# A change to a kernel

A Trainium2 kernel in Tile for eight cores. Each change is traced through the code before it is run; then its result is given, and at the end why.

## The inputs

From the reference program:

~~~python
D_MODEL = 1024
BATCH = 1
SEQ = 512
DEPTH = 2
DEC_BATCH = 1
DEC_SEQ = 256
PAST_LEN = 128
ATT_HEADS = 4
ATT_QK_DIM = 64
ATT_V_DIM = 128
ATT_WIDTH = ATT_HEADS * ATT_V_DIM
LSTM_HEADS = 4
LSTM_QK_DIM = 64
LSTM_V_DIM = 128
LSTM_WIDTH = LSTM_HEADS * LSTM_V_DIM
MIX_WIDTH = ATT_WIDTH + LSTM_WIDTH
N_GATES = 4 * LSTM_HEADS
COL_WIDTHS = (ATT_HEADS * 2 * ATT_QK_DIM,
              ATT_HEADS * 2 * ATT_QK_DIM,
              ATT_WIDTH,
              LSTM_HEADS * LSTM_QK_DIM,
              LSTM_HEADS * LSTM_QK_DIM,
              LSTM_WIDTH,
              LSTM_WIDTH,
              N_GATES)
IN_WIDTH = 512 + 512 + 512 + 256 + 256 + 512 + 512 + 16
V_COLS = ((1024, 1536), (2048, 2560))
D_FF = 2816
CONV_WIDTH = 3
Q_BLOCK = 128
CHUNK = 128
ALPHA = (2 * DEPTH) ** 0.25
BETA = (8 * DEPTH) ** -0.25
EPS = 1e-5
kernel_name = "hybrid_diffattn_mlstm_encoder"
_drawn_inputs = setup_float32
def setup_float32(seed: int = 0) -> dict:
    key = jax.random.key(0)
    ks = jax.random.split(key, 20)
    f32 = jnp.float32
    nrm = lambda k, shape: jax.random.normal(k, shape, f32)
    col = jnp.arange(IN_WIDTH)
    v_mask = ((col >= V_COLS[0][0]) & (col < V_COLS[0][1])) | ((col >= V_COLS[1][0]) & (col < V_COLS[1][1]))
    col_scale = jnp.where(v_mask, BETA, 1.0).astype(f32)
    w_in = nrm(ks[2], (DEPTH, D_MODEL, IN_WIDTH)) * (D_MODEL ** -0.5) * col_scale
    f_off = jnp.linspace(3.0, 6.0, LSTM_HEADS, dtype=f32)
    zero_h = jnp.zeros((LSTM_HEADS,), f32)
    gate_off = jnp.concatenate([zero_h, f_off, zero_h, f_off])
    gate_bias = gate_off + 0.1 * nrm(ks[3], (DEPTH, N_GATES))
    return {
        "x_prompt": nrm(ks[0], (BATCH, SEQ, D_MODEL)),
        "x_sample": nrm(ks[1], (DEC_BATCH, DEC_SEQ, D_MODEL)),
        "w_in": w_in,
        "gate_bias": gate_bias,
        "lam_q1": 0.1 * nrm(ks[4], (DEPTH, ATT_QK_DIM)),
        "lam_k1": 0.1 * nrm(ks[5], (DEPTH, ATT_QK_DIM)),
        "lam_q2": 0.1 * nrm(ks[6], (DEPTH, ATT_QK_DIM)),
        "lam_k2": 0.1 * nrm(ks[7], (DEPTH, ATT_QK_DIM)),
        "att_norm_g": 1.0 + 0.02 * nrm(ks[8], (DEPTH, ATT_WIDTH)),
        "lstm_norm_g": 1.0 + 0.02 * nrm(ks[9], (DEPTH, LSTM_WIDTH)),
        "w_out": nrm(ks[10], (DEPTH, MIX_WIDTH, D_MODEL)) * (MIX_WIDTH ** -0.5) * BETA,
        "ln1_g": 1.0 + 0.02 * nrm(ks[11], (DEPTH, D_MODEL)),
        "ln1_b": 0.02 * nrm(ks[12], (DEPTH, D_MODEL)),
        "w_gu": nrm(ks[13], (DEPTH, D_MODEL, 2 * D_FF)) * (D_MODEL ** -0.5) * BETA,
        "conv_w": nrm(ks[14], (DEPTH, CONV_WIDTH, D_FF)) * (CONV_WIDTH ** -0.5),
        "conv_b": 0.02 * nrm(ks[15], (DEPTH, D_FF)),
        "w_down": nrm(ks[16], (DEPTH, D_FF, D_MODEL)) * (D_FF ** -0.5) * BETA,
        "ln2_g": 1.0 + 0.02 * nrm(ks[17], (DEPTH, D_MODEL)),
        "ln2_b": 0.02 * nrm(ks[18], (DEPTH, D_MODEL)),
    }
def setup_float32(seed=0):
    import zlib
    import numpy as np
    out = dict(_drawn_inputs(seed))
    spreads = {}
    factors = {'lam_q1': 4.501,
     'lam_q2': 2.992,
     'lam_k2': 2.793,
     'att_norm_g': 8.0,
     'lstm_norm_g': 8.0,
     'conv_b': 8.0}
    for name, (base, spread) in spreads.items():
        noise = np.random.default_rng([zlib.crc32(name.encode()), seed]).standard_normal(out[name].shape)
        drawn = base * np.exp(spread * noise) if base else spread * noise
        out[name] = __import__('jax').numpy.asarray(drawn.astype(out[name].dtype))
    for name, factor in factors.items():
        out[name] = (out[name] * factor).astype(out[name].dtype)
    return out
def setup_inputs():
    return {k: jnp.asarray(v).astype(jnp.bfloat16) for k, v in setup_float32(0).items()}
~~~

## The kernel

This version passes the check below. Parts that the changes do not touch are left out, as marked.

~~~python
import math
import numpy as np
import concourse.bass as bass
from concourse import mybir
BF = mybir.dt.bfloat16
F32 = mybir.dt.float32
I32 = mybir.dt.int32
ACT = mybir.ActivationFunctionType
OP = mybir.AluOpType
AX = mybir.AxisListType
NCORES = 8
GROUPS = [list(range(NCORES))]
D = 1024
KD = 8
DEPTH = 2
FFC = 352
ALPHA = (2 * DEPTH) ** 0.25
EPS = 1e-5
NEG = -1.0e30
SEQS = {"A": 512, "B": 256}
FBLK = ((0, 128), (128, 128), (256, 96))
TOEP = 896
NSC = 48
def input_shard_spec():
    c8 = ("core_a", "core_b", "hbm")
    return {
        "conv_w": (None, None, c8),
        "conv_b": (None, c8),
    }
# ... lines 30 to 53 left out
def kernel(tc, ins, outs):
# ... lines 55 to 63 left out
    with ExitStack() as es:
        cst = es.enter_context(tc.sbuf_pool(name="cst", bufs=1))
        wp = es.enter_context(tc.sbuf_pool(name="wp", bufs=1))
        wd = es.enter_context(tc.sbuf_pool(name="wd", bufs=1))
        xp = es.enter_context(tc.sbuf_pool(name="xp", bufs=1))
        sp = es.enter_context(tc.sbuf_pool(name="sp", bufs=2))
        pp = es.enter_context(tc.psum_pool(name="pp", bufs=3))
        loads = []
        gate = dict(on=None)
        def load(out, in_, eng=None, chain=True, depth=4):
            ins_ = (eng or nc.sync).dma_start(out=out, in_=in_)
            if gate["on"] is not None:
                tc.add_manual_dep(
                    ins_.ins,
                    gate["on"].ins.name,
                    mybir.DependencyInfo(mybir.DependencyClass.Sync, mybir.DependencyReason.DATA),
                    reason="load after",
                )
                gate["on"] = None
            if chain:
                if len(loads) >= depth:
                    tc.add_manual_dep(
                        ins_.ins,
                        loads[-depth].ins.name,
                        mybir.DependencyInfo(mybir.DependencyClass.Sync, mybir.DependencyReason.DATA),
                        reason="pace the loads",
                    )
                loads.append(ins_)
            return ins_
        xin = {"A": ins["x_prompt"][0], "B": ins["x_sample"][0]}
        wt = {0: {}, 1: {}}
        def load_in(l, chain=True, between=None):
            w = ins["w_in"][l].rearrange("(k p) f -> p k f", p=128)
            wq = wp.tile([128, KD, 128], BF, name="wq")
            wk = wp.tile([128, KD, 128], BF, name="wk")
            wv = wp.tile([128, KD, 258], BF, name="wv")
            wg = wp.tile([128, KD, 16], BF, name="wg")
            load(wg[:], w[:, :, 3072:3088], chain=chain)
            if between:
                between()
            load(wv[:, :, 128:256], w[:, :, bass.ds(2048 + hid * 128, 128)], chain=chain)
            load(wv[:, :, 0:128], w[:, :, bass.ds(1024 + hid * 128, 128)], chain=chain)
            load(wk[:, :, 0:64], w[:, :, bass.ds(512 + pid * 64, 64)], chain=chain)
            load(wk[:, :, 64:128], w[:, :, bass.ds(1792 + hid * 64, 64)], chain=chain)
            load(wq[:, :, 0:64], w[:, :, bass.ds(pid * 64, 64)], chain=chain)
            load(wq[:, :, 64:128], w[:, :, bass.ds(1536 + hid * 64, 64)], chain=chain)
            wt[l].update(wq=wq, wk=wk, wv=wv, wg=wg)
        def load_lo(l):
            lo = wp.tile([128, KD, 512], BF, name="wlo")
            src = ins["w_in"][l].rearrange("(k p) f -> p k f", p=128)[:, :, 2560:3072]
            for q in range(2):
                load(lo[:, 4 * q : 4 * q + 4, :], src[:, 4 * q : 4 * q + 4, :])
            wt[l]["wlo"] = lo
        def load_out(l):
            wo = wp.tile([128, KD, D], BF, name="wo", tag="wo")
            src = ins["w_out"][l].rearrange("(k p) f -> p k f", p=128)
            for q in range(4):
                load(wo[:, 2 * q : 2 * q + 2, :], src[:, 2 * q : 2 * q + 2, :])
            wt[l]["wo"] = wo
        def load_gu(l):
            gu = wp.tile([128, KD, 2 * FFC], BF, name="wgu")
            src = ins["w_gu"][l].rearrange("(k p) f -> p k f", p=128)
            for q in range(2):
                load(gu[:, 4 * q : 4 * q + 4, 0:FFC], src[:, 4 * q : 4 * q + 4, bass.ds(pid * FFC, FFC)])
                load(gu[:, 4 * q : 4 * q + 4, FFC:], src[:, 4 * q : 4 * q + 4, bass.ds(2816 + pid * FFC, FFC)])
            wt[l]["wgu"] = gu
        def load_down(l):
            wdn = wd.tile([128, NCORES, 3, D], BF, name="wdn", tag="wdn")
            for r in range(NCORES):
                rows = ins["w_down"][l][r * FFC : (r + 1) * FFC]
                load(wdn[:, r, 0:2, :], rows[0:256].rearrange("(b p) f -> p b f", p=128))
                load(wdn[0:96, r, 2, :], rows[256:352])
            wt[l]["wdn"] = wdn
        window = dict(kind=None, ops=[], load=None)
        sets = {ACT.Exp: "natural_log_exp_and_others", ACT.Ln: "natural_log_exp_and_others", ACT.Gelu: "gelu_and_others"}
        def after(ins_, prev):
            tc.add_manual_dep(
                ins_.ins,
                prev.ins.name,
                mybir.DependencyInfo(mybir.DependencyClass.NoSync, mybir.DependencyReason.DATA),
                reason="activation table order",
            )
        def activation(out, in_, func, **kw):
            kind = sets[func]
            if window["kind"] != kind:
                ld = nc.scalar.preload_act_table_set(kind)
                for o in window["ops"]:
                    after(ld, o)
                window.update(kind=kind, ops=[], load=ld)
            ins_ = nc.scalar.activation(out, in_, func, **kw)
            after(ins_, window["load"])
            window["ops"].append(ins_)
            return ins_
        ident = cst.tile([128, 128], F32, name="ident")
        load(ident[:], ident_t[:, :], chain=False)
        xall = wd.tile([128, 6, D], BF, name="xall", tag="wdn")
        xnat = {"A": xall[:, 0:4], "B": xall[:, 4:6]}
        for b in range(2):
            load(xall[:, 4 + b], xin["B"][b * 128 : b * 128 + 128], eng=nc.scalar, chain=False)
        small = cst.tile([128, NSC], F32, name="small")
        gbias = cst.tile([128, 32], BF, name="gbias")
        def load_small():
            load(small[:], small_t[bass.ds(pid * 128, 128), :], chain=False)
            load(gbias[:], ins["gate_bias"].rearrange("l d -> (l d)").partition_broadcast(128), chain=False)
        load_in(0, chain=False, between=load_small)
        for b in range(4):
            load(xall[:, b], xin["A"][b * 128 : b * 128 + 128], chain=False)
        big = cst.tile([128, 2 * TOEP], F32, name="big")
        load(big[:], big_t[bass.ds(pid * 128, 128), :], chain=False)
        alibi = big[:, 0:TOEP]
        cmask = big[:, TOEP:]
        lamv = sp.tile([128, 4, 128], BF, name="lamv", tag="hgAt", bufs=1)
        for i, nm in enumerate(("lam_q1", "lam_k1", "lam_q2", "lam_k2")):
            load(lamv[:, i, :], ins[nm].rearrange("l d -> (l d)").partition_broadcast(128), chain=False)
        vec = sp.tile([12, D], BF, name="vec", tag="foB", bufs=1)
        nc.gpsimd.memset(vec[:], 0.0)
        for i, nm in enumerate(("ln1_g", "ln1_b", "ln2_g", "ln2_b")):
            load(vec[2 * i : 2 * i + 2, :], ins[nm][:, :], chain=False)
        load(vec[8:10, 0:512], ins["att_norm_g"][:, :], chain=False)
        load(vec[10:12, 0:512], ins["lstm_norm_g"][:, :], chain=False)
        cvec = cst.tile([8, FFC], BF, name="cvec")
        load(cvec[0:6, :], ins["conv_w"].rearrange("l j f -> (l j) f"), chain=False)
        load(cvec[6:8, :], ins["conv_b"][:, :], chain=False)
        load_lo(0)
        load_out(0)
        load_gu(0)
        identb = cst.tile([128, 128], BF, name="identb")
        nc.vector.tensor_copy(identb[:], ident[:])
        onesb_mean = cst.tile([128, 128], BF, name="onesb_mean")
        nc.vector.memset(onesb_mean[:], 1.0 / D)
        onesb_am = cst.tile([128, 128], BF, name="onesb_am")
        nc.vector.memset(onesb_am[:], -ALPHA / D)
        epst = cst.tile([128, 1], F32, name="epst")
        nc.vector.memset(epst[:], EPS)
        onesb_hd = cst.tile([128, 128], BF, name="onesb_hd")
        nc.vector.memset(onesb_hd[:], 1.0 / 128)
        onesb = cst.tile([128, 128], BF, name="onesb")
        nc.vector.memset(onesb[:], 1.0)
        ones6 = cst.tile([6, 128], F32, name="ones6")
        nc.vector.memset(ones6[:], 1.0)
        ones1 = cst.tile([128, 1], BF, name="ones1")
        nc.vector.memset(ones1[:], 1.0)
        alpha_id = cst.tile([128, 2, 128], BF, name="alpha_id")
        alpha_hi = float(np.float32(np.round(ALPHA * 128) / 128))
        nc.vector.tensor_scalar(out=alpha_id[:, 0, :], in0=ident[:], scalar1=alpha_hi, scalar2=None, op0=OP.mult)
        nc.vector.tensor_scalar(out=alpha_id[:, 1, :], in0=ident[:], scalar1=ALPHA - alpha_hi, scalar2=None, op0=OP.mult)
        fsend = {}
        for s in ("B", "A"):
            fsend[s] = cst.tile([128, NCORES, 3, SEQS[s] // NCORES], BF, name=f"fsend{s}")
            nc.gpsimd.memset(fsend[s][96:128, :, 2, :], 0.0)
        dsc = small[:, 0:1]
        dinv = small[:, 1:2]
        evy = {}
        xb = {}
        def x_transpose(s):
            evy[s] = sp.tile([128, KD, SEQS[s]], BF, name=f"evy{s}", bufs=1)
            for b in range(SEQS[s] // 128):
                tps = pp.tile([128, KD, 128], BF, name="tps", tag="mm")
                for k in range(KD):
                    nc.tensor.transpose(tps[:, k, :], xnat[s][:, b, k * 128 : (k + 1) * 128], identb[:])
                half = KD // 2
                nc.vector.tensor_copy(evy[s][:, 0:half, b * 128 : b * 128 + 128], tps[:, 0:half, :])
                nc.scalar.copy(evy[s][:, half:, b * 128 : b * 128 + 128], tps[:, half:, :])
                yield
            tl = SEQS[s] // NCORES
            xb[s] = sp.tile([128, KD, tl], BF, name=f"xb{s}")
            nc.gpsimd.tensor_copy(xb[s][:], evy[s][:, :, bass.ds(pidg * tl, tl)])
            yield
        gb = cst.tile([128, 2, 2], F32, name="gb")
        def gate_bias_cols():
            gtmp = cst.tile([128, 16], F32, name="gtmp")
            for l in range(DEPTH):
                for q in range(2):
                    nc.vector.tensor_tensor(
                        out=gtmp[:], in0=gbias[:, l * 16 : l * 16 + 16], in1=small[:, 2 + 16 * q : 18 + 16 * q], op=OP.mult
                    )
                    nc.vector.tensor_reduce(out=gb[:, l, q : q + 1], in_=gtmp[:], axis=AX.X, op=OP.add)
        vecT = cst.tile([128, KD, 12], F32, name="vecT")
        vecB = cst.tile([128, KD, 12], BF, name="vecB")
        convT = cst.tile([128, 3, 8], F32, name="convT")
        coef = cst.tile([128, 2], F32, name="coef")
        gain = cst.tile([128, 2, 2, 4], F32, name="gain")
        def lambdas():
            lprod = sp.tile([128, 2, 128], F32, name="lprod", tag="tf", bufs=4)
            nc.vector.tensor_tensor(out=lprod[:], in0=lamv[:, 0:4:2, :], in1=lamv[:, 1:4:2, :], op=OP.mult)
            lsum = cst.tile([128, 2, 2], F32, name="lsum")
            nc.vector.tensor_reduce(
                out=lsum[:], in_=lprod[:].rearrange("p a (l d) -> p a l d", l=2), axis=AX.X, op=OP.add
            )
            lexp = cst.tile([128, 2, 2], F32, name="lexp")
            activation(lexp[:], lsum[:], ACT.Exp)
            lam = cst.tile([128, 2], F32, name="lam")
            nc.vector.tensor_tensor(out=lam[:], in0=lexp[:, 0, :], in1=lexp[:, 1, :], op=OP.subtract)
            for l in range(DEPTH):
                li = 0.8 - 0.6 * math.exp(-0.3 * l)
                nc.vector.tensor_scalar(
                    out=coef[:, l : l + 1], in0=lam[:, l : l + 1], scalar1=li, scalar2=-1.0, op0=OP.add, op1=OP.mult
                )
                nc.vector.scalar_tensor_tensor(
                    out=coef[:, l : l + 1], in0=coef[:, l : l + 1], scalar=dsc, in1=dinv, op0=OP.mult, op1=OP.add
                )
        def channel_vectors():
            vps = pp.tile([128, KD, 12], BF, name="vps", tag="tp", bufs=1)
            for k in range(KD):
                nc.tensor.transpose(vps[:, k, :], vec[0:12, k * 128 : (k + 1) * 128], identb[0:12, 0:12])
            nc.vector.tensor_copy(vecT[:], vps[:])
            nc.vector.tensor_copy(vecB[:], vps[:])
            cps = pp.tile([128, 3, 8], BF, name="cps", tag="tp", bufs=1)
            for i, (o, n) in enumerate(FBLK):
                nc.tensor.transpose(cps[0:n, i, :], cvec[0:8, o : o + n], identb[0:8, 0:8])
            nc.vector.memset(convT[:], 0.0)
            nc.vector.tensor_copy(convT[:, 0:2, :], cps[:, 0:2, :])
            nc.vector.tensor_copy(convT[0:96, 2, :], cps[0:96, 2, :])
            for l in range(DEPTH):
                li = 0.8 - 0.6 * math.exp(-0.3 * l)
                nc.vector.tensor_scalar(
                    out=gain[:, l, 0, :], in0=vecT[:, 0:4, 8 + l], scalar1=1.0 - li, scalar2=None, op0=OP.mult
                )
                nc.vector.tensor_copy(gain[:, l, 1, :], vecT[:, 0:4, 10 + l])
        def gate_weights(l):
            w = wt[l]
            for q in range(2):
                t = sp.tile([128, KD, 16], F32, name="gwt", bufs=1)
                gw = nc.vector.tensor_tensor(
                    out=t[:],
                    in0=w["wg"][:],
                    in1=small[:, 2 + 16 * q : 18 + 16 * q].unsqueeze(1).to_broadcast([128, KD, 16]),
                    op=OP.mult,
                )
                if l:
                    after(gw, mark["fsend", l - 1, "A"])
                r = sp.tile([128, KD], F32, name="gwr", bufs=1)
                nc.vector.tensor_reduce(out=r[:], in_=t[:], axis=AX.X, op=OP.add)
                nc.vector.tensor_copy(w["wv"][:, :, 256 + q], r[:])
        state = {"A": {}, "B": {}}
        mark = {}
        def project(l, s):
            n = SEQS[s]
            nb = n // 128
            w = wt[l]
            ev = evy[s]
            G = sp.tile([128, 2, nb], F32, name=f"G{s}", bufs=1)
            v = sp.tile([128, nb, 256], BF, name=f"v{s}", bufs=1)
            state[s].update(v=v, G=G)
            for b in range(nb):
                ps = pp.tile([128, 512], F32, name=f"pv{s}", tag="mm")
                for k in range(KD):
                    mm = nc.tensor.matmul(
                        ps[:, 0:258], ev[:, k, b * 128 : b * 128 + 128], w["wv"][:, k, :], start=k == 0, stop=k == KD - 1
                    )
                    mark.setdefault(("in", l, s), mm)
                nc.scalar.copy(v[:, b, :], ps[:, 0:256])
                nc.vector.tensor_tensor(out=G[:, :, b], in0=ps[:, 256:258], in1=gb[:, l, :], op=OP.add)
                yield
            kT = sp.tile([128, n], BF, name=f"kT{s}", bufs=1)
            qT = sp.tile([128, n], BF, name=f"qT{s}", bufs=1)
            state[s].update(kT=kT, qT=qT)
            for dst, nm in ((kT, "wk"), (qT, "wq")):
                ps = pp.tile([128, 512], F32, name=f"p{nm}{s}", tag="mm")
                for k in range(KD):
                    nc.tensor.matmul(ps[:, 0:n], w[nm][:, k, :], ev[:, k, :], start=k == 0, stop=k == KD - 1)
                if nm == "wk":
                    nc.vector.tensor_copy(dst[:], ps[:, 0:n])
                else:
                    nc.scalar.mul(dst[:], ps[:, 0:n], 0.125)
                yield
        def gates(s):
            n = SEQS[s] // 128
            G = state[s]["G"]
            ab = sp.tile([128, n], F32, name=f"g_ab{s}", bufs=1)
            nc.scalar.activation(ab[:], G[:, 1, :], ACT.Abs)
            ex = sp.tile([128, n], F32, name=f"g_ex{s}", bufs=1)
            activation(ex[:], ab[:], ACT.Exp, scale=-1.0)
            ln = sp.tile([128, n], F32, name=f"g_ln{s}", bufs=1)
            activation(ln[:], ex[:], ACT.Ln, bias=1.0)
            lf = sp.tile([128, n], F32, name=f"g_lf{s}", bufs=1)
            nc.vector.scalar_tensor_tensor(out=lf[:], in0=G[:, 1, :], scalar=0.0, in1=ln[:], op0=OP.min, op1=OP.subtract)
            tp = pp.tile([n, 2, 128], F32, name=f"g_tp{s}", tag="sm", bufs=2)
# ... lines 342 to 344 left out
            row = sp.tile([n, 2, 128], F32, name=f"g_row{s}", bufs=1)
# ... lines 346 to 348 left out
            bf_ = sp.tile([n, 128], F32, name=f"g_bf{s}", bufs=1)
            nc.vector.tensor_tensor_scan(out=bf_[:], data0=ones6[0:n, :], data1=lfr, initial=0.0, op0=OP.mult, op1=OP.add)
            tot = bf_[:, 127:128]
            pre = pp.tile([n, 2], F32, name=f"g_pre{s}", tag="sm", bufs=2)
            nc.tensor.matmul(pre[:, 0:1], small[0:n, 34 : 34 + n], tot, start=True, stop=True)
            t1 = sp.tile([n, 128], F32, name=f"g_t1{s}", bufs=1)
# ... lines 355 to 357 left out
            B = sp.tile([n, 128], F32, name=f"g_B{s}", bufs=1)
            nc.vector.scalar_tensor_tensor(out=B[:], in0=bf_[:], scalar=pre[:, 0:1], in1=t1[:], op0=OP.add, op1=OP.add)
            u = sp.tile([n, 128], F32, name=f"g_u{s}", bufs=1)
            nc.vector.tensor_tensor(out=u[:], in0=igr, in1=B[:], op=OP.subtract)
            cf = sp.tile([n, 128], F32, name=f"g_cf{s}", bufs=1)
            nc.vector.tensor_tensor_scan(out=cf[:], data0=u[:], data1=u[:], initial=NEG, op0=OP.max, op1=OP.max)
            cb = sp.tile([n, 128], F32, name=f"g_cb{s}", bufs=1)
# ... lines 365 to 368 left out
            dg = sp.tile([n, n], F32, name=f"g_dg{s}", bufs=1)
            nc.vector.tensor_scalar(out=dg[:], in0=ident[0:n, 0:n], scalar1=cf[:, 127:128], scalar2=None, op0=OP.mult)
            bm = pp.tile([n, n], F32, name=f"g_bm{s}", tag="sm", bufs=2)
            nc.tensor.matmul(bm[:], ones6[0:n, 0:n], dg[:], start=True, stop=True)
            bmm = sp.tile([n, n], F32, name=f"g_bmm{s}", bufs=1)
            nc.vector.tensor_tensor(out=bmm[:], in0=bm[:], in1=small[0:n, 40 : 40 + n], op=OP.add)
            cpre = sp.tile([n, 1], F32, name=f"g_cpre{s}", bufs=1)
            nc.vector.tensor_reduce(out=cpre[:], in_=bmm[:], axis=AX.X, op=OP.max)
            yield
            df = sp.tile([n, 128], F32, name=f"g_df{s}", bufs=1)
            nc.vector.tensor_tensor(out=df[:], in0=cb[:], in1=cf[:], op=OP.subtract)
            nc.vector.scalar_tensor_tensor(out=df[:], in0=df[:], scalar=small[0:n, 0:1], in1=cf[:], op0=OP.mult, op1=OP.add)
            nc.vector.tensor_scalar(out=df[:], in0=df[:], scalar1=cpre[:], scalar2=-1.0, op0=OP.max, op1=OP.mult)
            rr = sp.tile([n, 2, 128], F32, name=f"g_rr{s}", bufs=1)
            nc.vector.tensor_tensor(out=rr[:, 0, :], in0=df[:], in1=B[:], op=OP.min)
            nc.vector.tensor_tensor(out=rr[:, 1, :], in0=rr[:, 0, :], in1=B[:], op=OP.subtract)
            yield
            up = pp.tile([128, 2, n], F32, name=f"g_up{s}", tag="sm", bufs=2)
            nc.tensor.matmul(up[:, 0, :], u[:], ident[0:n, 0:n], start=True, stop=True)
            nc.tensor.matmul(up[:, 1, :], rr[:, 1, :], ident[0:n, 0:n], start=True, stop=True)
            ucol = sp.tile([128, n], F32, name=f"g_ucol{s}", bufs=1)
            nc.vector.tensor_copy(ucol[:], up[:, 0, :])
            ecol = sp.tile([128, n], F32, name=f"g_ecol{s}", bufs=1)
            activation(ecol[:], up[:, 1, :], ACT.Exp)
            state[s].update(ucol=ucol, ecol=ecol, rr=rr)
            yield
        def mixers(l, s):
            n = SEQS[s]
            nb = n // 128
            tl = n // NCORES
            st = state[s]
            rr = st["rr"]
            send = sp.tile([128, NCORES, 2, tl], BF, name=f"msend{s}", bufs=1)
            rb = pp.tile([128, 512], F32, name="rb", tag="sc", bufs=2)
# ... lines 403 to 406 left out
            rbs = sp.tile([128, 512], F32, name="m_rbs", tag="mt", bufs=5)
            nc.scalar.copy(rbs[:, 0:n], rb[:, 0:n])
            mt = []
            for sb in range(nb):
                t = sp.tile([128, 512], F32, name="m_t", tag="mt", bufs=5)
# ... lines 412 to 414 left out
            pT = sp.tile([128, nb, n], BF, name=f"pT{s}", tag=f"pT{s}", bufs=1)
            sq = sp.tile([128, nb, n], BF, name=f"sq{s}", tag=f"sq{s}", bufs=1)
            pend = []
            def tail(qb, p, sm, pe, ps2):
                rc = sp.tile([128, 1], F32, name="a_rc")
                nc.vector.reciprocal(rc[:], sm[:])
                nc.vector.tensor_scalar(
                    out=p[:, 0:n], in0=p[:, 0:n], scalar1=rc[:], scalar2=coef[:, l : l + 1], op0=OP.mult, op1=OP.mult
                )
                tp = pp.tile([128, 4, 128], BF, name="a_tp", tag="tp", bufs=1)
                for kb in range(nb):
                    nc.tensor.transpose(tp[:, kb, :], p[:, kb * 128 : kb * 128 + 128], identb[:])
                nc.vector.tensor_tensor(out=sq[:, qb, :], in0=ps2[:, 0:n], in1=pe[:, 0:n], op=OP.mult)
                eng = nc.scalar.copy if qb % 2 == 0 else nc.vector.tensor_copy
                eng(pT[:, :, qb * 128 : qb * 128 + 128], tp[:, 0:nb, :])
            for qb in range(nb):
                o = 384 - 128 * qb
                blk = slice(qb * 128, qb * 128 + 128)
                ps = pp.tile([128, 512], F32, name="sc", tag="sc", bufs=2)
                nc.tensor.matmul(ps[:, 0:n], st["qT"][0:64, blk], st["kT"][0:64, :], start=True, stop=True)
                nt = sp.tile([128, 512], F32, name="a_nt", tag="tf", bufs=4)
                mx = sp.tile([128, 1], F32, name="a_mx")
# ... lines 437 to 440 left out
                p = sp.tile([128, 512], BF, name="a_p", bufs=2)
                sm = sp.tile([128, 1], F32, name="a_sm")
                activation(p[:, 0:n], nt[:, 0:n], ACT.Exp, scale=-1.0, bias=mx[:], accum_out=sm[:])
                pe = sp.tile([128, 512], F32, name="m_pe", tag="tf", bufs=4)
# ... lines 445 to 447 left out
                ps2 = pp.tile([128, 512], F32, name="kq", tag="sc", bufs=2)
# ... lines 449 to 453 left out
            den = pp.tile([128, 4], F32, name="den", tag="sm", bufs=2)
# ... lines 455 to 459 left out
            dd = sp.tile([128, 4], F32, name="m_dd")
            nc.scalar.activation(dd[:, 0:nb], den[:, 0:nb], ACT.Abs)
            num = pp.tile([128, 4, 128], F32, name="num", tag="mm")
# ... lines 463 to 469 left out
            hn = sp.tile([128, 4, 128], BF, name="m_hn", bufs=1)
            nc.vector.tensor_tensor(
                out=hn[:, 0:nb, :], in0=num[:, 0:nb, :], in1=dd[:, 0:nb].unsqueeze(2).to_broadcast([128, nb, 128]), op=OP.mult
            )
            ops = pp.tile([128, 512], F32, name="ops", tag="mm")
            for kb in range(nb):
                nc.tensor.matmul(ops[:, 0:n], st["v"][:, kb, 0:128], pT[:, kb, :], start=kb == 0, stop=kb == nb - 1)
            nc.scalar.copy(send[:, :, 0, :], ops[:, 0:n].rearrange("p (r t) -> p r t", t=tl))
            tp = pp.tile([128, 4, 128], BF, name="m_tp", tag="tp", bufs=1)
            for jb in range(nb):
                nc.tensor.transpose(tp[:, jb, :], hn[:, jb, :], identb[:])
            nc.vector.tensor_copy(send[:, :, 1, :], tp[:, 0:nb, :].rearrange("p b (r t) -> p (b r) t", t=tl))
            st["send"] = send
            yield
        def alltoall(dst, src):
            with tc.collective(replica_groups=GROUPS, shared_outs=[dst], sems=1) as cc:
                (recv,) = cc.sems
                inc = cc.remote_dma_broadcast_einops(dst, src, remote_sem=recv, rearrange="R p S f -> S p R f")
                cc.wait_inc(recv, inc, acquire=[dst], expected_ns=2000)
        def allgather(dst, src, pattern="R p f -> S p R f"):
            with tc.collective(replica_groups=GROUPS, shared_outs=[dst], sems=1) as cc:
                (recv,) = cc.sems
                inc = cc.remote_dma_broadcast_einops(dst, src, remote_sem=recv, repeat=pattern)
                cc.wait_inc(recv, inc, acquire=[dst], expected_ns=3000)
        def mix_exchange(s):
            tl = SEQS[s] // NCORES
            got = sp.tile([128, NCORES, 2, tl], BF, name=f"mgot{s}", bufs=1)
            alltoall(got[:].rearrange("p r a t -> p r (a t)"), state[s]["send"][:].rearrange("p r a t -> p r (a t)"))
            state[s]["got"] = got
        def ogate(l, s):
            tl = SEQS[s] // NCORES
            ps = pp.tile([128, 4, tl], F32, name="ogp", tag="mm")
            for h in range(4):
                for k in range(KD):
                    nc.tensor.matmul(
                        ps[:, h, :], wt[l]["wlo"][:, k, h * 128 : h * 128 + 128], xb[s][:, k, :], start=k == 0, stop=k == KD - 1
                    )
            e = sp.tile([128, 4, tl], F32, name=f"oe{s}", bufs=1)
            nc.vector.tensor_scalar(out=e[:], in0=ps[:], scalar1=-80.0, scalar2=None, op0=OP.max)
            activation(e[:], e[:], ACT.Exp, scale=-1.0)
            activation(e[:], e[:], ACT.Ln, bias=1.0)
            activation(e[:], e[:], ACT.Exp, scale=-1.0)
            gg = sp.tile([128, 4, tl], F32, name=f"gg{s}", bufs=1)
            nc.vector.tensor_tensor(
                out=gg[:], in0=e[:], in1=gain[:, l, 1, :].unsqueeze(2).to_broadcast([128, 4, tl]), op=OP.mult
            )
            state[s]["gg"] = gg
        def rsqrt(out, v):
            activation(v, v, ACT.Ln, bias=epst[:])
            activation(out, v, ACT.Exp, scale=-0.5)
        def residual(s):
            tl = SEQS[s] // NCORES
            mp = pp.tile([128, 2, 64], F32, name=f"xm{s}", tag="sm", bufs=2)
            for k in range(KD):
                nc.tensor.matmul(mp[:, 0, 0:tl], onesb_am[:], xb[s][:, k, :], start=k == 0, stop=k == KD - 1)
            nm = sp.tile([128, tl], BF, name=f"nm{s}", bufs=1)
            nc.vector.tensor_copy(nm[:], mp[:, 0, 0:tl])
            yp = pp.tile([128, KD, tl], F32, name="yp", tag="mm")
            state[s].update(yp=yp, nm=nm)
            residual_half(s, 0)
        def residual_half(s, h):
            tl = SEQS[s] // NCORES
            yp = state[s]["yp"]
            sl = slice(4 * h, 4 * h + 4)
            flat = yp[:, sl, :].rearrange("p k t -> p (k t)")
            xflat = xb[s][:, sl, :].rearrange("p k t -> p (k t)")
            nc.tensor.matmul(flat, alpha_id[:, 0, :], xflat, start=True, stop=False)
            nc.tensor.matmul(flat, alpha_id[:, 1, :], xflat, start=False, stop=False)
            nc.tensor.matmul(
                yp[:, sl, :], identb[:], state[s]["nm"][:].unsqueeze(1).to_broadcast([128, 4, tl]), start=False, stop=False
            )
        def half_done(s, h):
            st = state[s]
            tl = SEQS[s] // NCORES
            if h == 0:
                st["zb"] = sp.tile([128, KD, tl], BF, name=f"zb{s}", tag=f"w1{s}", bufs=1)
                st["zq"] = sp.tile([128, KD, tl], BF, name=f"zq{s}", tag=f"w2{s}", bufs=1)
            sl = slice(4 * h, 4 * h + 4)
            nc.scalar.activation(st["zq"][:, sl, :], st["yp"][:, sl, :], ACT.Square)
            nc.vector.tensor_copy(st["zb"][:, sl, :], st["yp"][:, sl, :])
        def layer_norm(l, which, s):
            tl = SEQS[s] // NCORES
            shp = [128, KD, tl]
            gi = (0 if which == 1 else 4) + l
            t = state[s]
            mp = pp.tile([128, 2, 64], F32, name=f"lnst{s}", tag="sm", bufs=2)
            for i, src in ((0, "zb"), (1, "zq")):
                for k in range(KD):
                    nc.tensor.matmul(mp[:, i, 0:tl], onesb_mean[:], t[src][:, k, :], start=k == 0, stop=k == KD - 1)
            mu = sp.tile([128, tl], BF, name=f"ln_mu{s}", bufs=1)
            nc.vector.tensor_copy(mu[:], mp[:, 0, 0:tl])
            m2 = sp.tile([128, tl], F32, name=f"ln_m2{s}", bufs=1)
            nc.vector.tensor_tensor(out=m2[:], in0=mu[:], in1=mu[:], op=OP.mult)
            va = sp.tile([128, tl], F32, name=f"ln_va{s}", bufs=1)
            nc.vector.tensor_tensor(out=va[:], in0=mp[:, 1, 0:tl], in1=m2[:], op=OP.subtract)
            nc.vector.tensor_scalar(out=va[:], in0=va[:], scalar1=0.0, scalar2=None, op0=OP.max)
            rs = sp.tile([128, tl], BF, name=f"ln_rs{s}", bufs=1)
            rsqrt(rs[:], va[:])
            zc = sp.tile(shp, BF, name=f"ln_zc{s}", tag=f"hg{s}t", bufs=1)
            nc.vector.tensor_tensor(out=zc[:], in0=t["zb"][:], in1=mu[:].unsqueeze(1).to_broadcast(shp), op=OP.subtract)
            zn = sp.tile(shp, BF, name=f"ln_zn{s}", tag=f"w3{s}", bufs=1)
            nc.vector.tensor_tensor(
                out=zn[:], in0=zc[:], in1=vecB[:, :, gi].unsqueeze(2).to_broadcast(shp), op=OP.mult
            )
            nc.vector.tensor_tensor(out=zc[:], in0=zn[:], in1=rs[:].unsqueeze(1).to_broadcast(shp), op=OP.mult)
            xo = sp.tile(shp, BF, name=f"xb{s}")
            nc.vector.tensor_tensor(
                out=xo[:], in0=zc[:], in1=vecB[:, :, gi + 2].unsqueeze(2).to_broadcast(shp), op=OP.add
            )
            xb[s] = xo
        def gather_x(s):
            ev = sp.tile([128, KD, SEQS[s]], BF, name=f"evy{s}", bufs=1)
            allgather(ev[:], xb[s][:], "R p k t -> S p k (R t)")
            evy[s] = ev
        def out_proj(l, s):
            tl = SEQS[s] // NCORES
            got = state[s]["got"]
            residual(s)
            yield
            gv = got[:].rearrange("p (h j) a t -> p h j (a t)", j=2)
            x = sp.tile([128, 4, 2 * tl], BF, name=f"hx{s}", tag=f"w1{s}", bufs=1)
            nc.vector.tensor_tensor(out=x[:], in0=gv[:, :, 0, :], in1=gv[:, :, 1, :], op=OP.add)
            sq = sp.tile([128, 4, 2 * tl], BF, name=f"hsq{s}", tag=f"w2{s}", bufs=1)
            nc.scalar.activation(sq[:], x[:], ACT.Square)
            nq = 8 * tl // 128
            ms = pp.tile([128, 4], F32, name="ms", tag="sm", bufs=2)
            sqf = sq[:].rearrange("p h t -> p (h t)")
            for q in range(nq):
                nc.tensor.matmul(ms[:, q : q + 1], sqf[:, q * 128 : q * 128 + 128], onesb_hd[:, 0:1], start=True, stop=True)
            xg = sp.tile([128, 4, 2 * tl], F32, name=f"hg{s}", tag=f"hg{s}t", bufs=1)
            nc.vector.tensor_tensor(
                out=xg[:, :, 0:tl], in0=x[:, :, 0:tl], in1=gain[:, l, 0, :].unsqueeze(2).to_broadcast([128, 4, tl]), op=OP.mult
            )
            rc = sp.tile([128, nq], F32, name=f"hrc{s}", bufs=1)
            activation(rc[:], ms[:, 0:nq], ACT.Ln, bias=epst[:])
            activation(rc[:], rc[:], ACT.Exp, scale=-0.5)
            r = pp.tile([128, 512], F32, name="hr", tag="mm")
            for q in range(nq):
                dg = sp.tile([128, 128], BF, name="h_dg", bufs=3)
                nc.vector.tensor_scalar(out=dg[:], in0=identb[:], scalar1=rc[:, q : q + 1], scalar2=None, op0=OP.mult)
                nc.tensor.matmul(r[:, q * 128 : q * 128 + 128], onesb[:], dg[:], start=True, stop=True)
            nc.vector.tensor_tensor(out=xg[:, :, tl:], in0=x[:, :, tl:], in1=state[s]["gg"][:], op=OP.mult)
            mx = sp.tile([128, 2, 4, tl], BF, name=f"mix{s}", tag=f"w3{s}", bufs=1)
            nc.vector.tensor_tensor(
                out=mx[:].rearrange("p a h t -> p h a t"),
                in0=xg[:].rearrange("p h (a t) -> p h a t", a=2),
                in1=r[:, 0 : 8 * tl].rearrange("p (h a t) -> p h a t", h=4, a=2),
                op=OP.mult,
            )
            yield
            yp = state[s]["yp"]
            mv = mx[:].rearrange("p a h t -> p (a h) t")
            for dk in range(KD):
                for k in range(KD):
                    nc.tensor.matmul(
                        yp[:, dk, :], wt[l]["wo"][:, k, dk * 128 : dk * 128 + 128], mv[:, k, :], start=False, stop=k == KD - 1 and dk % 4 == 3
                    )
                if dk % 4 == 3:
                    half_done(s, dk // 4)
                    if dk == 3:
                        residual_half(s, 1)
            yield
            layer_norm(l, 1, s)
            yield
        def ffn_up(l, s):
            n = SEQS[s]
            tl = n // NCORES
            ev = evy[s]
            w = wt[l]["wgu"]
            send = fsend[s]
            for i, (o, m) in enumerate(FBLK):
                gp = pp.tile([128, 512], F32, name="gp", tag="mm")
                for k in range(KD):
                    mm = nc.tensor.matmul(gp[0:m, 0:n], w[:, k, o : o + m], ev[:, k, :], start=k == 0, stop=k == KD - 1)
                    mark.setdefault(("up", l, s), mm)
                c = sp.tile([128, 512], F32, name="f_c", tag="tf", bufs=4)
                nc.scalar.activation(
                    c[0:m, 0:n], gp[0:m, 0:n], ACT.Identity,
                    scale=convT[0:m, i, 3 * l + 1 : 3 * l + 2], bias=convT[0:m, i, 6 + l : 7 + l],
                )
                nc.vector.scalar_tensor_tensor(
                    out=c[0:m, 1:n], in0=gp[0:m, 0 : n - 1], scalar=convT[0:m, i, 3 * l : 3 * l + 1], in1=c[0:m, 1:n],
                    op0=OP.mult, op1=OP.add,
                )
                nc.vector.scalar_tensor_tensor(
                    out=c[0:m, 0 : n - 1], in0=gp[0:m, 1:n], scalar=convT[0:m, i, 3 * l + 2 : 3 * l + 3], in1=c[0:m, 0 : n - 1],
                    op0=OP.mult, op1=OP.add,
                )
                g = sp.tile([128, 512], F32, name="f_g", tag="tf", bufs=4)
                activation(g[0:m, 0:n], c[0:m, 0:n], ACT.Gelu)
                yield
                upp = pp.tile([128, 512], F32, name="upp", tag="mm")
                for k in range(KD):
                    nc.tensor.matmul(
                        upp[0:m, 0:n], w[:, k, FFC + o : FFC + o + m], ev[:, k, :], start=k == 0, stop=k == KD - 1
                    )
                mark["fsend", l, s] = nc.vector.tensor_tensor(
                    out=send[0:m, :, i, :],
                    in0=upp[0:m, 0:n].rearrange("p (r t) -> p r t", t=tl),
                    in1=g[0:m, 0:n].rearrange("p (r t) -> p r t", t=tl),
                    op=OP.mult,
                )
                yield
        def ffn_exchange(s):
            got = sp.tile([128, NCORES, 3, SEQS[s] // NCORES], BF, name=f"fgot{s}", bufs=1)
            alltoall(got[:].rearrange("p r a t -> p r (a t)"), fsend[s][:].rearrange("p r a t -> p r (a t)"))
            state[s]["fgot"] = got
        def ffn_down(l, s):
            got = state[s]["fgot"]
            w = wt[l]["wdn"]
            residual(s)
            yp = state[s]["yp"]
            for dk in range(KD):
                i = 0
                for r in range(NCORES):
                    for b, (o, m) in enumerate(FBLK):
                        mm = nc.tensor.matmul(
                            yp[:, dk, :], w[0:m, r, b, dk * 128 : dk * 128 + 128], got[0:m, r, b, :],
                            start=False, stop=i == 3 * NCORES - 1 and dk % 4 == 3,
                        )
                        mark.setdefault(("down", l, s), mm)
                        i += 1
                if dk % 4 == 3:
                    half_done(s, dk // 4)
                    if dk == 3:
                        residual_half(s, 1)
                    yield
            layer_norm(l, 2, s)
            yield
        def finish(s):
            tl = SEQS[s] // NCORES
            op = pp.tile([64, KD, 128], BF, name="fop", tag="tp", bufs=1)
            for k in range(KD):
                nc.tensor.transpose(op[0:tl, k, :], xb[s][:, k, :], identb[:])
            o = sp.tile([tl, D], BF, name=f"fo{s}", tag="hgAt" if s == "A" else "foB", bufs=1)
            nc.vector.tensor_copy(o[:, 0:512], op[0:tl, 0:4].rearrange("t k d -> t (k d)"))
            nc.scalar.copy(o[:, 512:], op[0:tl, 4:].rearrange("t k d -> t (k d)"))
            pool, tag = (wp, "wo") if s == "B" else (wd, "wdn")
            al = pool.tile([tl, NCORES, D], BF, name=f"fall{s}", tag=tag)
            allgather(al[:], o[:])
            dst = outs[0 if s == "A" else 1][0].rearrange("(r t) d -> t r d", t=tl)
            nc.sync.dma_start(out=dst, in_=al[:])
        def run(g, n=1000):
            for _ in range(n):
                if next(g, "end") == "end":
                    return
        def weave(*plan):
            for g, n in plan:
                run(g, n)
        def chain(*gens):
            for g in gens:
                yield from g
        run(x_transpose("B"))
        gate_bias_cols()
        gate_weights(0)
        pB = project(0, "B")
        run(pB, 2)
        gB = gates("B")
        tA = x_transpose("A")
        weave((gB, 1), (pB, 1), (gB, 1), (pB, 1), (tA, 1), (gB, 1), (tA, 1), (gB, 1), (tA, 1))
        lambdas()
        weave((gB, 100), (tA, 100))
        load_down(0)
        pA = project(0, "A")
        for l in range(DEPTH):
            more = l + 1 < DEPTH
            mB = mixers(l, "B")
            gA = gates("A")
            mA = mixers(l, "A")
            run(pA, 4)
            run(gA, 3)
            run(pA)
            run(gA)
            run(mB)
            mix_exchange("B")
            if l == 0:
                channel_vectors()
            run(mA, 2)
            ogate(l, "B")
            ogate(l, "A")
            run(mA)
            mix_exchange("A")
            oB = out_proj(l, "B")
            oA = out_proj(l, "A")
            run(oB, 3)
            run(oA, 2)
            run(oB)
            gather_x("B")
            run(oA)
            gather_x("A")
            run(ffn_up(l, "B"))
            ffn_exchange("B")
            run(ffn_up(l, "A"))
            ffn_exchange("A")
            if more:
                gate["on"] = mark["up", l, "A"]
                load_in(l + 1)
                load_lo(l + 1)
                load_out(l + 1)
            dB = ffn_down(l, "B")
            dA = ffn_down(l, "A")
            run(dB)
            if more:
                gather_x("B")
            else:
                finish("B")
            run(dA)
            if more:
                gate["on"] = mark["down", l, "A"]
                load_gu(l + 1)
                gather_x("A")
                gate_weights(l + 1)
                run(project(l + 1, "B"))
                run(gates("B"))
                pA = project(l + 1, "A")
                run(pA, 1)
                gate["on"] = mark["in", l + 1, "A"]
                load_down(l + 1)
            else:
                finish("A")
~~~

## The check

Each version is built for the chip and then run in the instruction-level simulator with its race detector on. The run must end, and the outputs must be finite and agree with the reference within bounds. A version can fail by a data race, a semaphore race, a deadlock, NaN or inf, wrong values, a read of memory that it has not written, or a refusal by the build. The simulator fills memory that was never written with NaN and refuses most reads of bytes that still belong to an earlier tile. Tile gives a tile its slot at its first write; tiles of one tag take their slots in the order in which the code first writes them, while other ready work may be reordered; a deadlock over slots is found when the kernel is built. The race detector takes semaphore waits and drains, with what follows from them, as order. Queue order serves between TensorE's matmuls and transposes, except in the row-tile case below; on another engine it does not order a compute instruction's write after an earlier compute instruction's read, whatever the distance. It also counts as data races, when nothing orders them, two engines on one PSUM bank and 32-partition quadrant, reads included; two matmuls from different row tiles of one tiling mode into one bank and quadrant; and two Pool instructions in which different Q7 cores both read or both write the same 16 partitions, the cores being counted from each operand's start partition. A wait on an engine's compute instruction covers its earlier compute instructions. Most reads of SBUF or PSUM bytes last written under another tensor's name are refused, padding included.

## Change 1, to the kernel above

~~~diff
--- before.py
+++ after.py
@@ -158,16 +158,16 @@
         load(ident[:], ident_t[:, :], chain=False)
         xall = wd.tile([128, 6, D], BF, name="xall", tag="wdn")
         xnat = {"A": xall[:, 0:4], "B": xall[:, 4:6]}
-        for b in range(2):
-            load(xall[:, 4 + b], xin["B"][b * 128 : b * 128 + 128], eng=nc.scalar, chain=False)
+        for b in range(4):
+            load(xall[:, b], xin["A"][b * 128 : b * 128 + 128], eng=nc.scalar, chain=False)
         small = cst.tile([128, NSC], F32, name="small")
         gbias = cst.tile([128, 32], BF, name="gbias")
         def load_small():
             load(small[:], small_t[bass.ds(pid * 128, 128), :], chain=False)
             load(gbias[:], ins["gate_bias"].rearrange("l d -> (l d)").partition_broadcast(128), chain=False)
         load_in(0, chain=False, between=load_small)
-        for b in range(4):
-            load(xall[:, b], xin["A"][b * 128 : b * 128 + 128], chain=False)
+        for b in range(2):
+            load(xall[:, 4 + b], xin["B"][b * 128 : b * 128 + 128], chain=False)
         big = cst.tile([128, 2 * TOEP], F32, name="big")
         load(big[:], big_t[bass.ds(pid * 128, 128), :], chain=False)
         alibi = big[:, 0:TOEP]
@@ -481,20 +481,20 @@
             nc.vector.tensor_copy(send[:, :, 1, :], tp[:, 0:nb, :].rearrange("p b (r t) -> p (b r) t", t=tl))
             st["send"] = send
             yield
-        def alltoall(dst, src):
+        def alltoall(dst, src, ns):
             with tc.collective(replica_groups=GROUPS, shared_outs=[dst], sems=1) as cc:
                 (recv,) = cc.sems
                 inc = cc.remote_dma_broadcast_einops(dst, src, remote_sem=recv, rearrange="R p S f -> S p R f")
-                cc.wait_inc(recv, inc, acquire=[dst], expected_ns=2000)
-        def allgather(dst, src, pattern="R p f -> S p R f"):
+                cc.wait_inc(recv, inc, acquire=[dst], expected_ns=ns)
+        def allgather(dst, src, ns, pattern="R p f -> S p R f"):
             with tc.collective(replica_groups=GROUPS, shared_outs=[dst], sems=1) as cc:
                 (recv,) = cc.sems
                 inc = cc.remote_dma_broadcast_einops(dst, src, remote_sem=recv, repeat=pattern)
-                cc.wait_inc(recv, inc, acquire=[dst], expected_ns=3000)
+                cc.wait_inc(recv, inc, acquire=[dst], expected_ns=ns)
         def mix_exchange(s):
             tl = SEQS[s] // NCORES
             got = sp.tile([128, NCORES, 2, tl], BF, name=f"mgot{s}", bufs=1)
-            alltoall(got[:].rearrange("p r a t -> p r (a t)"), state[s]["send"][:].rearrange("p r a t -> p r (a t)"))
+            alltoall(got[:].rearrange("p r a t -> p r (a t)"), state[s]["send"][:].rearrange("p r a t -> p r (a t)"), 1300 if s == "A" else 950)
             state[s]["got"] = got
         def ogate(l, s):
             tl = SEQS[s] // NCORES
@@ -559,7 +559,7 @@
             mu = sp.tile([128, tl], BF, name=f"ln_mu{s}", bufs=1)
             nc.vector.tensor_copy(mu[:], mp[:, 0, 0:tl])
             m2 = sp.tile([128, tl], F32, name=f"ln_m2{s}", bufs=1)
-            nc.vector.tensor_tensor(out=m2[:], in0=mu[:], in1=mu[:], op=OP.mult)
+            nc.scalar.activation(m2[:], mp[:, 0, 0:tl], ACT.Square)
             va = sp.tile([128, tl], F32, name=f"ln_va{s}", bufs=1)
             nc.vector.tensor_tensor(out=va[:], in0=mp[:, 1, 0:tl], in1=m2[:], op=OP.subtract)
             nc.vector.tensor_scalar(out=va[:], in0=va[:], scalar1=0.0, scalar2=None, op0=OP.max)
@@ -579,7 +579,7 @@
             xb[s] = xo
         def gather_x(s):
             ev = sp.tile([128, KD, SEQS[s]], BF, name=f"evy{s}", bufs=1)
-            allgather(ev[:], xb[s][:], "R p k t -> S p k (R t)")
+            allgather(ev[:], xb[s][:], 3500 if s == "A" else 2050, "R p k t -> S p k (R t)")
             evy[s] = ev
         def out_proj(l, s):
             tl = SEQS[s] // NCORES
@@ -672,7 +672,7 @@
                 yield
         def ffn_exchange(s):
             got = sp.tile([128, NCORES, 3, SEQS[s] // NCORES], BF, name=f"fgot{s}", bufs=1)
-            alltoall(got[:].rearrange("p r a t -> p r (a t)"), fsend[s][:].rearrange("p r a t -> p r (a t)"))
+            alltoall(got[:].rearrange("p r a t -> p r (a t)"), fsend[s][:].rearrange("p r a t -> p r (a t)"), 1700 if s == "A" else 1150)
             state[s]["fgot"] = got
         def ffn_down(l, s):
             got = state[s]["fgot"]
@@ -704,9 +704,9 @@
             o = sp.tile([tl, D], BF, name=f"fo{s}", tag="hgAt" if s == "A" else "foB", bufs=1)
             nc.vector.tensor_copy(o[:, 0:512], op[0:tl, 0:4].rearrange("t k d -> t (k d)"))
             nc.scalar.copy(o[:, 512:], op[0:tl, 4:].rearrange("t k d -> t (k d)"))
-            pool, tag = (wp, "wo") if s == "B" else (wd, "wdn")
+            pool, tag = (wp, "wo") if s == "A" else (wd, "wdn")
             al = pool.tile([tl, NCORES, D], BF, name=f"fall{s}", tag=tag)
-            allgather(al[:], o[:])
+            allgather(al[:], o[:], 3500 if s == "A" else 2050)
             dst = outs[0 if s == "A" else 1][0].rearrange("(r t) d -> t r d", t=tl)
             nc.sync.dma_start(out=dst, in_=al[:])
         def run(g, n=1000):
@@ -719,46 +719,31 @@
         def chain(*gens):
             for g in gens:
                 yield from g
-        run(x_transpose("B"))
+        run(x_transpose("A"))
         gate_bias_cols()
         gate_weights(0)
-        pB = project(0, "B")
-        run(pB, 2)
-        gB = gates("B")
-        tA = x_transpose("A")
-        weave((gB, 1), (pB, 1), (gB, 1), (pB, 1), (tA, 1), (gB, 1), (tA, 1), (gB, 1), (tA, 1))
+        run(project(0, "A"))
+        run(gates("A"))
+        run(x_transpose("B"))
+        run(project(0, "B"))
         lambdas()
-        weave((gB, 100), (tA, 100))
+        run(gates("B"))
         load_down(0)
-        pA = project(0, "A")
         for l in range(DEPTH):
             more = l + 1 < DEPTH
-            mB = mixers(l, "B")
-            gA = gates("A")
-            mA = mixers(l, "A")
-            run(pA, 4)
-            run(gA, 3)
-            run(pA)
-            run(gA)
-            run(mB)
-            mix_exchange("B")
+            run(mixers(l, "A"))
+            mix_exchange("A")
+            ogate(l, "A")
+            ogate(l, "B")
             if l == 0:
                 channel_vectors()
-            run(mA, 2)
-            ogate(l, "B")
-            ogate(l, "A")
-            run(mA)
-            mix_exchange("A")
-            oB = out_proj(l, "B")
             oA = out_proj(l, "A")
-            run(oB, 3)
-            run(oA, 2)
-            run(oB)
-            gather_x("B")
             run(oA)
             gather_x("A")
-            run(ffn_up(l, "B"))
-            ffn_exchange("B")
+            run(mixers(l, "B"))
+            mix_exchange("B")
+            run(out_proj(l, "B"))
+            gather_x("B")
             run(ffn_up(l, "A"))
             ffn_exchange("A")
             if more:
@@ -766,24 +751,24 @@
                 load_in(l + 1)
                 load_lo(l + 1)
                 load_out(l + 1)
-            dB = ffn_down(l, "B")
-            dA = ffn_down(l, "A")
-            run(dB)
+            run(ffn_down(l, "A"))
+            if more:
+                gather_x("A")
+            else:
+                finish("A")
+            run(ffn_up(l, "B"))
+            ffn_exchange("B")
+            run(ffn_down(l, "B"))
             if more:
                 gather_x("B")
+                gate["on"] = mark["down", l, "B"]
+                load_gu(l + 1)
+                gate_weights(l + 1)
+                run(project(l + 1, "A"))
+                run(gates("A"))
+                run(project(l + 1, "B"))
+                run(gates("B"))
+                gate["on"] = mark["in", l + 1, "B"]
+                load_down(l + 1)
             else:
                 finish("B")
-            run(dA)
-            if more:
-                gate["on"] = mark["down", l, "A"]
-                load_gu(l + 1)
-                gather_x("A")
-                gate_weights(l + 1)
-                run(project(l + 1, "B"))
-                run(gates("B"))
-                pA = project(l + 1, "A")
-                run(pA, 1)
-                gate["on"] = mark["in", l + 1, "A"]
-                load_down(l + 1)
-            else:
-                finish("A")
~~~

### Trace

1. The diff, hunk by hunk.
 a. Input loads: the four A blocks of `xall` move to `nc.scalar` and come first; the two B blocks move to the default queue after `load_in(0)`. Tag `wdn`, slices 0..3 and 4..5.
 b. `alltoall` and `allgather` take `ns`, which goes to `expected_ns`; five call sites pass it.
 c. `layer_norm`: `m2` is now a ScalarE Square of `mp[:, 0, 0:tl]` (PSUM tag `sm`) instead of a VectorE `mu*mu`.
 d. `finish`: `fallA` goes to `wp`/`wo`, `fallB` to `wd`/`wdn`.
 e. Prologue: A goes first, and transposes, projections and gates run whole instead of woven.
 f. Layer body: mixers A, exchange A, `ogate` A and B, then `channel_vectors()` at l = 0, `out_proj` A, `gather_x` A, then B's mixers, exchange, projection and gather, then the FFNs A before B. The gates on loads use the B marks `("down", l, "B")` and `("in", l+1, "B")`.

2. Hunk a. Does each block get written once, under `xall`, before its read? A: `load(xall[:, b], ...)` for b = 0, 1, 2, 3; B: `xall[:, 4 + b]` gives 4, 5. The readers are `xnat["A"] = xall[:, 0:4]` and `xnat["B"] = xall[:, 4:6]`. All six blocks are covered and Tile orders the transposes after the DMAs. `load_down(0)`, which takes the same `wdn` slot, is written after both `x_transpose` runs, so the slot is free by then. Nothing is wrong here.

3. Hunk b. Argument positions: `alltoall(dst, src, ns)` gets three positionals; `allgather(ev[:], xb[s][:], 3500 ..., "R p k t -> S p k (R t)")` puts the number in `ns` and the string in `pattern`; `finish` omits the pattern and keeps the default. `inc` and `recv` in `cc.wait_inc(recv, inc, acquire=[dst], ...)` are untouched, so the waited count is the same. Only the expected time differs.

4. Hunk c. Is the operand legal? ScalarE reads fp32 PSUM and writes fp32 SBUF; the Trainium skill on PSUM allows the read. Neighbours: `nc.vector.tensor_copy(mu[:], mp[:, 0, 0:tl])` reads the same bank and quadrants, and two engines reading one bank at once collide, reads included. Both name the tile `mp`, and same-bank accesses of two engines within a tensor are serialized by the dependency tracker. The later `in0=mp[:, 1, 0:tl]` is VectorE again and waits for `m2`. Square is already called without `activation()` in `half_done`, and it is one of the cheap functions in `sets`-independent use. Numerically, m2 becomes the square of the unrounded mean, which shifts the variance only slightly. Closed by the tracking on `mp`.

5. Hunk d. Sizes: `fallA` is [64, 8, 1024] bf16, 8*1024*2 = 16384 bytes per partition; `wo` is 8*1024*2 = 16384. `fallB` has the same 16384 against `wdn` with 8*3*1024*2 = 49152. Are the old readers done in program order? `finish("A")` at l = 1 follows `out_proj(1, "B")`, the last reader of `wo`. `finish("B")` follows `ffn_down(1, "B")`, the last reader of `wdn`. No cycle over slots.

6. Hunk e. `gate_bias_cols()` writes `gb` before `project(0, "A")` reads it. `gate_weights(0)` fills `wv[:, :, 256:258]` before the matmul over all 258 columns. `project` fills `G` before `gates`. `lambdas()` writes `coef` before any `mixers`; parts of `gates` and `mixers` are left out, and nothing is guessed of them. `lamv` holds `hgAt` until `lambdas()` reads it, which is before the first `ln_zcA`/`hgA` write.

7. Hunk f, load slots. At l = 0, `load_in(1)` needs wq, wk, wv, wg free: both `project(0, ...)` ended in the prologue. `load_lo(1)` needs `wlo`: `ogate(0, "A")` and `ogate(0, "B")` precede. `load_out(1)` needs `wo`: `out_proj(0, "B")` precedes. `load_gu(1)` needs `wgu`: `ffn_up(0, "B")` precedes. `load_down(1)` needs `wdn`: `ffn_down(0, "B")` precedes. The marks `("up", l, "A")`, `("down", l, "B")`, `("in", l+1, "B")` and `("fsend", l-1, "A")` are all set before use. The pacing of depth 4 follows code order. No cycle appears.

8. Hunk f, activations. `xbA` has two slots: #1 from `x_transpose`, #2 from LN1, #3 from LN2 reuses #1, whose last readers (`ogate`, `residual` in `out_proj`) come earlier. `evyA` is retaken by `gather_x("A")` after `project(0, "A")`, and again after `ffn_up(0, "A")`. These close.

9. Hunk f, `channel_vectors`. What does it write? `vecT`, `vecB`, `convT` and `gain`, the last by `out=gain[:, l, 0, :]` and `nc.vector.tensor_copy(gain[:, l, 1, :], vecT[:, 0:4, 10 + l])`. Who reads `gain`? `out_proj` reads `gain[:, l, 0, :]`, and `ogate` reads `in1=gain[:, l, 1, :].unsqueeze(2).to_broadcast([128, 4, tl])` to form `gg`.
 Before the change: mix exchange B, `channel_vectors()` at l = 0, `run(mA, 2)`, then `ogate(l, "B")` and `ogate(l, "A")`: written first.
 After the change, the trip l = 0: `run(mixers(0, "A"))`, `mix_exchange("A")`, `ogate(0, "A")`, `ogate(0, "B")`, and only then `channel_vectors()`. Is there another writer of `gain` earlier? `gain = cst.tile([128, 2, 2, 4], F32, name="gain")` only declares it; no memset follows, `lambdas()` writes `coef` and `lsum`-style tiles, and `gate_bias_cols` writes `gb`. The left-out lines lie before the pool setup or inside `gates` and `mixers`, whose printed parts do not name `gain`.
 Could the scheduler move the later copy forward? A read traced before a write gives a WAR edge, so the write is held after the read. So `gg` for A and B in layer 0 takes `gain[:, 0, 1, :]`, 4 fp32 per partition, with no writer at all, in every schedule.

10. Consequence. `gain` has not even had its first write, so it has no slot at that read; if the read is let through, the bytes are NaN filler, `gg` is NaN, and `xg[:, :, tl:]` and both outputs follow. The first event is the read itself. At l = 1 the read would be in order, since `channel_vectors()` filled both layers, but l = 0 comes first. The other `channel_vectors` products (`vecB` in `layer_norm`, `convT` in `ffn_up`, `gain[:, l, 0, :]` in `out_proj`) are read after the call.

11. Weighing. Steps 2 to 8 show no fault. Step 9 is certain on any schedule: the first `ogate` multiplies by `gain` before `channel_vectors()` has written it. The forecast is a failure as a read of memory never written; NaN spreading on the way is the second reading of the same fault, and a stop over the slotless tile in the build the third.

Verdict before the run: it reads memory that it has not written, or goes out of bounds (chance of passing: 3 in 100).

### Result

The version read memory that it had not written, or went out of bounds.

~~~text
concourse.bass_interp.WorkerFailure: Worker process crashed during simulation: 1 (exit code 1), 2 (exit code 1), 3 (exit code 1), 4 (exit code 1), 5 (exit code 1), 6 (exit code 1), 7 (exit code 1), 8 (exit code 1)
Worker 1 raised RuntimeError: Attempt to read data for sbuf tensor gain_199 (id: 37) accessed memory that's uninitialized
(The other workers' errors are in this exception's `raised`, and on stderr.)
~~~

## Trying a fix

Step 9 found it: the refused sbuf tensor gain_199 is the tile `gain`, read in `ogate(0, "A")` with no writer before it. `channel_vectors()` must be traced before both `ogate` calls, as a scheduler cannot reverse their order. Moving only that call keeps the A-first order.

~~~diff
--- before.py
+++ after.py
@@ -734,8 +734,8 @@
             run(mixers(l, "A"))
             mix_exchange("A")
+            if l == 0:
+                channel_vectors()
             ogate(l, "A")
             ogate(l, "B")
-            if l == 0:
-                channel_vectors()
             oA = out_proj(l, "A")
             run(oA)
~~~

Both `ogate` calls of layer 0 now read `gain[:, 0, 1, :]` after its copy, and the dependency tracker orders them. `vps` and `cps` still take the single `tp` slot after A's `m_tp`, so no tile, size or count changes. The remaining risk is a second fault hidden by the early stop: the collectives in A-first order, or the ScalarE Square on `mp`. Neither shows one on reading, so a pass is likely. Chance of passing: 86 in 100.

The patched version passed the check.

The pass confirms step 9's cause: with `channel_vectors()` ahead of both `ogate` calls, every printed read of `gain` follows its writes. The patch cures the fault and keeps the A-first order and the rest of the change. It gives up only the late place of that call. The hunks passed together, so none is proven alone; the patched version was not run on a chip.

## Why change 1 failed

The deciding rule is that most reads of bytes never written are refused, this VectorE read of `gain` among them; it comes from the check's description. Tile orders accesses as they are traced, so a write that comes later in the code is held behind the read and cannot supply it. In the kernel before the change, `channel_vectors()` stood after `mix_exchange("B")` and ahead of both `ogate` calls, which protected the layer-0 read.

A chip would be harmed too: the layer-0 output-gate gain would be whatever bytes lay in SBUF, so nothing would make `gg` and both outputs right. That was not run.

The trace in hindsight. The forecast was right. Step 9 decided it, and step 11 put the read itself first, as the message does. Step 1b is false where it counts five call sites that pass `ns`: there are four, in `mix_exchange`, `gather_x`, `ffn_exchange` and `finish`. Step 10 is right that `gain` has had no write before that read; the program was built and ran, and the message reports an access to the memory of an sbuf tensor. The result thereby settles step 11's third reading, a stop in the build: there was none. Step 10's NaN spreading was not reached. The sizes 16384 and 49152, and 4 fp32 per partition, recount correctly. Steps 6 and 9 touch the left-out parts of `gates` and `mixers`, and step 9 leans on their printed lines not naming `gain`. No second fault was named, and the patched version's pass shows none.

To carry over. When a change reorders the calls of a kernel's setup and layer helpers, list for each one-time helper the constant tiles it writes, and check that the call still precedes every reader of them.
